# Hybrid HGRN and Mamba-2 block with convolutional gated feed-forward

A Trainium2 kernel in Tile, and a series of changes to it. Each change is traced through the code, then its result is given.

The kernel runs one transformer-style block on 528 tokens, 16 meta tokens and 512 sequence tokens, with features on the partitions. `ahead` loads weight chunks into three-buffer tags of `wp` and splits each into `hi` and `lo`; `product` then forms three products per block, each as two matmuls, into two-bank PSUM tiles of `pj`. Two groups of Mamba heads run first, then eight calls of `hgrn_head`, then the output projection, the 22 steps of paired `conv3` calls and the down projection. Almost every SBUF intermediate takes a slot of tag `g` in `gp`, 2,112 bytes wide, which is released after the last access to its tile. Semaphores are generated from the tile accesses, so data dependencies and slot releases order the engines.

## The inputs

The reference program's inputs, by name, type and shape:

~~~text
x: float32 [1, 512, 1024]
meta_tokens: float32 [16, 1024]
norm1_w: float32 [1, 1024]
w_in: float32 [1, 1024, 6672]
hg_lb_logits: float32 [2, 1024]
hg_norm_w: float32 [1, 1024]
m2_conv_w: float32 [1, 4, 1536]
m2_conv_b: float32 [1, 1536]
m2_dt_bias: float32 [1, 16]
m2_a_log: float32 [1, 16]
m2_d: float32 [1, 16]
m2_norm_w: float32 [1, 1024]
w_out: float32 [1, 2048, 1024]
norm2_w: float32 [1, 1024]
ffn_w_up: float32 [1, 1024, 5632]
ffn_conv_w: float32 [1, 3, 5632]
ffn_conv_b: float32 [1, 5632]
ffn_w_down: float32 [1, 2816, 1024]
final_norm_w: float32 [1024]
~~~

## The kernel

This version passes the check below.

~~~python
from contextlib import ExitStack
import concourse.bass as bass
import concourse.tile as tile
from concourse import mybir
from concourse._compat import with_exitstack
F32 = mybir.dt.float32
F32R = mybir.dt.float32r
I32 = mybir.dt.int32
AF = mybir.ActivationFunctionType
ALU = mybir.AluOpType
PSUM = bass.MemoryType.PSUM
DRAM = bass.MemoryType.DRAM
P = 128
SEQ = 512
META = 16
NT = META + SEQ
T0 = META - 2
NB = 4
DM = 1024
KD = DM // P
FF = 2816
KF = FF // P
NH = 8
MH = 16
EPS = 1e-6
HALF = 272
O = 512 - HALF
C_N1 = 0
C_LA = C_N1 + KD
C_LB = C_LA + NH
C_HN = C_LB + NH
C_CW = C_HN + NH
C_CB = C_CW + 48
C_D = C_CB + 12
C_MN = C_D + 8
C_N2 = C_MN + 8
C_FW = C_N2 + KD
C_FB = C_FW + 132
C_FN = C_FB + 44
C_BI = C_FN + KD
C_AL = C_BI + MH
C_ALL = C_AL + MH
GBUFS = 67
@with_exitstack
def tile_block(ctx: ExitStack, tc: tile.TileContext, xT, w_in, w_dt, w_out, w_up, w_down,
               par, consts, consti, out, dbg=None):
    nc = tc.nc
    V, A, G, PE = nc.vector, nc.scalar, nc.gpsimd, nc.tensor
    cp = ctx.enter_context(tc.tile_pool(name="cp", bufs=1))
    wp = ctx.enter_context(tc.tile_pool(name="wp", bufs=3))
    gp = ctx.enter_context(tc.tile_pool(name="gp", bufs=GBUFS))
    sp = ctx.enter_context(tc.tile_pool(name="sp", bufs=2))
    pj = ctx.enter_context(tc.tile_pool(name="pj", bufs=2, space=PSUM))
    px = ctx.enter_context(tc.tile_pool(name="px", bufs=4, space=PSUM))
    dp = ctx.enter_context(tc.tile_pool(name="dp", bufs=1, space=DRAM))
    def slot(name, n=NT, dtype=F32, parts=P):
        return gp.tile([parts, n], dtype, tag="g", name=name)
    def bank(name):
        return px.tile([P, 512], F32, tag="px", name=name)
    def banks2(name):
        return pj.tile([P, 1024], F32, tag="pj", name=name)
    def dump(name, ap):
        if dbg is not None and name in dbg:
            nc.sync.dma_start(dbg[name], ap)
    def bc(ap, n):
        return ap.unsqueeze(len(ap.shape)).broadcast_to(list(ap.shape) + [n])
    def blk(b):
        return (0, META) if b == 0 else (META + (b - 1) * P, META + b * P)
    pt = cp.tile([P, C_ALL], F32, name="pt")
    cf = cp.tile([P, 3, P], F32, name="cf")
    maskA = cp.tile([P, P], I32, name="maskA")
    def col(c):
        return pt[:, c:c + 1]
    ident, ones, maskC = cf[:, 0, :], cf[:, 1, :], cf[:, 2, :]
    eps = cp.tile([P, 1], F32, name="eps")
    V.memset(eps, EPS)
    QT, FT, IT, GT, ZT, XT, BT, CT = 0, 8, 16, 24, 32, 40, 48, 50
    order = [BT, CT, XT, XT + 1, XT + 2, XT + 3, BT + 1, CT + 1, XT + 4, XT + 5, XT + 6, XT + 7]
    order += [ZT + j for j in range(8)]
    for h in range(NH):
        order += [FT + h, QT + h, IT + h]
    order += [GT + h for h in range(NH)]
    chunks = [(("in", j), w_in[j], KD) for j in order]
    oorder = [(0, 1), (1, 1), (0, 0), (1, 0)]
    for j in range(2, KD):
        oorder += [(j, 1), (j, 0)]
    chunks += [(("out", j, s), w_out[j][:, s * KD * P:(s + 1) * KD * P], KD) for j, s in oorder]
    for j in range(KF):
        chunks += [(("up", j), w_up[j], KD), (("up", KF + j), w_up[KF + j], KD)]
    for j in range(KD):
        chunks += [(("dn", j, k0), w_down[j][:, k0 * P:(k0 + kc) * P], kc) for k0, kc in ((0, 8), (8, 8), (16, 6))]
    wdone = {}
    wnext = [0]
    def ahead(n, split=1):
        while wnext[0] < min(n, len(chunks)):
            key, src, kc = chunks[wnext[0]]
            name = "_".join(map(str, key))
            with tc.high_priority(offset=100000):
                raw = wp.tile([P, KD * P], F32, tag="raw", name=f"raw_{name}")
                hi = wp.tile([P, KD * P], F32R, tag="whi", name=f"whi_{name}")
                lo = wp.tile([P, KD * P], F32R, tag="wlo", name=f"wlo_{name}")
                step = kc * P // split
                for c in range(0, kc * P, step):
                    d = slice(c, c + step)
                    nc.sync.dma_start(raw[:, d], src[:, d])
                    A.activation(hi[:, d], raw[:, d], AF.Copy)
                    G.tensor_tensor(lo[:, d], raw[:, d], hi[:, d].bitcast(F32), ALU.subtract)
            wdone[key] = (hi, lo)
            wnext[0] += 1
    used = [0]
    def weights(*key):
        used[0] += 1
        ahead(used[0] + 2)
        return wdone.pop(key)
    def product(groups, xh, xl, t0, nk, k0=0):
        for k in range(len(xh)):
            first, last = k0 + k == 0, k0 + k == nk - 1
            for ps, (hi, lo) in groups:
                wh, wl = hi[:, k * P:(k + 1) * P], lo[:, k * P:(k + 1) * P]
                for w, x, s, e in ((wh, xh[k], first, False), (wh, xl[k], False, False), (wl, xh[k], False, last)):
                    for a0, a1 in ((t0, HALF), (HALF, NT)):
                        PE.matmul(ps[:, O + a0:O + a1], w, x[:, a0:a1], start=s, stop=e)
    uh, ul, xt = [], [], []
    for k in range(KD):
        t = slot(f"x{k}")
        if k == 0:
            ahead(1, split=4)
            nc.scalar.dma_start(pt[:], par)
        nc.sync.dma_start(t[:], xT[:, k, :])
        if k == 1:
            ahead(2)
        xt.append(t)
    nc.scalar.dma_start(cf[:], consts)
    wdt = cp.tile([P, KD * 16], F32, name="wdt")
    nc.scalar.dma_start(wdt[:], w_dt)
    nc.scalar.dma_start(maskA[:], consti)
    acc = None
    for k in range(KD):
        hi, lo = slot(f"u{k}_hi", dtype=F32R), slot(f"u{k}_lo", dtype=F32R)
        A.activation(hi[:], xt[k][:], AF.Copy, scale=col(C_N1 + k))
        V.scalar_tensor_tensor(lo[:], xt[k][:], col(C_N1 + k), hi[:].bitcast(F32), ALU.mult, ALU.subtract)
        uh.append(hi)
        ul.append(lo)
        sq = slot(f"sq{k}")
        if k % 2:
            A.activation(sq[:], xt[k][:], AF.Square)
        else:
            G.tensor_tensor(sq[:], xt[k][:], xt[k][:], ALU.mult)
        if acc is None:
            acc = sq
        else:
            V.tensor_tensor(acc[:], acc[:], sq[:], ALU.add)
    first = [banks2("pj_b0"), banks2("pj_c0")]
    w0 = [weights("in", BT), weights("in", CT)]
    product(list(zip(first, w0)), uh, ul, 0, KD)
    rstd1 = slot("rstd1")
    for n, (a0, a1) in enumerate(((0, HALF), (HALF, NT))):
        p = bank(f"psn{n}")
        PE.matmul(p[:, 0:a1 - a0], ones, acc[:, a0:a1], start=True, stop=True)
        A.activation(rstd1[:, a0:a1], p[:, 0:a1 - a0], AF.Ln, bias=eps[:], scale=1.0 / DM)
    A.activation(rstd1[:], rstd1[:], AF.Exp, scale=-0.5)
    count = [2]
    def proj(j, t0=0, ps=None):
        if ps is None:
            assert order[count[0]] == j
            count[0] += 1
            w = weights("in", j)
            ps = banks2(f"pj{j}")
            product([(ps, w)], uh, ul, t0, KD)
        r = slot(f"pr{j}")
        with tc.high_priority(offset=100000):
            V.tensor_tensor(r[:, t0:], ps[:, O + t0:O + NT], rstd1[:, t0:], ALU.mult)
        return r
    wdp = cp.tile([P, KD, P], F32R, name="wdp")
    G.memset(wdp[:].bitcast(F32), 0.0)
    wd3 = wdt[:].rearrange("p (k m) -> p k m", k=KD)
    A.activation(wdp[:, :, 0:16], wd3, AF.Copy)
    V.tensor_tensor(wdp[:, :, 32:48], wd3, wdp[:, :, 0:16].bitcast(F32), ALU.subtract)
    dtx = slot("dtx", parts=MH)
    dtl = slot("dtl", parts=MH)
    for n, (a0, a1) in enumerate(((0, HALF), (HALF, NT))):
        p = bank(f"psd{n}")
        for k in range(KD):
            PE.matmul(p[:, 0:a1 - a0], wdp[:, k, :], uh[k][:, a0:a1], start=k == 0, stop=False)
            PE.matmul(p[:, 0:a1 - a0], wdp[:, k, :], ul[k][:, a0:a1], start=False, stop=k == KD - 1)
        A.activation(dtl[:, a0:a1], p[32:32 + MH, 0:a1 - a0], AF.Copy)
        V.tensor_tensor(dtx[:, a0:a1], p[0:MH, 0:a1 - a0], dtl[:, a0:a1], ALU.add)
    V.tensor_tensor(dtx[:], dtx[:], rstd1[0:MH, :], ALU.mult)
    pst = bank("pst")
    for b in range(NB + 1):
        a0, a1 = blk(b)
        PE.transpose(pst[0:a1 - a0, b * MH:(b + 1) * MH], dtx[:, a0:a1], ident[0:MH, 0:MH])
    dm = cp.tile([P, 4, NB + 1, MH], F32, name="dm")
    x_, e_, z_, p_ = dm[:, 0], dm[:, 1], dm[:, 2], dm[:, 3]
    dt = cp.tile([P, NB + 1, MH], F32, name="dt")
    da = cp.tile([P, NB + 1, MH], F32, name="da")
    acm = cp.tile([P, NB + 1, MH], F32, name="acm")
    V.memset(x_[:, 0, :], 0.0)
    V.tensor_tensor(x_[0:META, 0, :], pst[0:META, 0:MH], pt[0:META, C_BI:C_BI + MH], ALU.add)
    V.tensor_tensor(x_[:, 1:], pst[:, MH:].rearrange("p (b h) -> p b h", h=MH)[:, 0:NB],
                    pt[:, C_BI:C_BI + MH].unsqueeze(1).broadcast_to([P, NB, MH]), ALU.add)
    V.scalar_tensor_tensor(e_, x_, -1.0, x_, ALU.mult, ALU.min)
    A.activation(e_, e_, AF.Exp)
    V.tensor_scalar(z_, e_, 2.0, None, ALU.add)
    V.reciprocal(z_, z_)
    V.tensor_tensor(z_, z_, e_, ALU.mult)
    V.tensor_tensor(e_, z_, z_, ALU.mult)
    V.tensor_scalar(p_, e_, 2.0 / 17, None, ALU.mult)
    for n in (15, 13, 11, 9, 7, 5, 3):
        V.scalar_tensor_tensor(p_, p_, 2.0 / n, e_, ALU.add, ALU.mult)
    V.scalar_tensor_tensor(p_, p_, 2.0, z_, ALU.add, ALU.mult)
    V.scalar_tensor_tensor(dt[:], x_, 0.0, p_, ALU.max, ALU.add)
    na = cp.tile([P, MH], F32, name="na")
    A.activation(na[:], pt[:, C_AL:C_AL + MH], AF.Exp)
    V.scalar_tensor_tensor(da[:], dt[:], -1.0, na[:].unsqueeze(1).broadcast_to([P, NB + 1, MH]), ALU.mult, ALU.mult)
    psa = bank("psa")
    NA = (NB + 1) * MH
    PE.matmul(psa[:, 0:MH], maskC[0:META, :], da[0:META, 0, :], start=True, stop=True)
    PE.matmul(psa[:, MH:NA], maskC, da[:, 1:, :], start=True, stop=True)
    PE.matmul(psa[:, NA:NA + MH], ones[0:META, :], da[0:META, 0, :], start=True, stop=True)
    PE.matmul(psa[:, NA + MH:NA + NB * MH], ones, da[:, 1:NB, :], start=True, stop=True)
    V.tensor_copy(acm[:], psa[:, 0:NA].rearrange("p (b h) -> p b h", h=MH))
    dec = cp.tile([P, NB, MH], F32, name="dec")
    dtd = cp.tile([P, NB, MH], F32, name="dtd")
    pl3 = psa[:, NA:NA + NB * MH].rearrange("p (b h) -> p b h", h=MH)
    V.tensor_tensor(dtd[:], pl3, acm[:, 0:NB, :], ALU.subtract)
    V.tensor_scalar(dtd[:], dtd[:], 0.0, None, ALU.min)
    A.activation(dec[:], pl3, AF.Exp)
    A.activation(dtd[:], dtd[:], AF.Exp)
    V.tensor_tensor(dtd[:], dtd[:], dt[:, 0:NB, :], ALU.mult)
    psr, psr0 = bank("psr"), bank("psr0")
    PE.transpose(psr0[0:MH, 0:META], acm[0:META, 0, :], ident[0:META, 0:META])
    for b in range(NB):
        PE.transpose(psr[0:MH, b * P:(b + 1) * P], acm[:, b + 1, :], ident)
    acr = slot("acr", parts=MH)
    V.tensor_copy(acr[:, 0:META], psr0[0:MH, 0:META])
    V.tensor_copy(acr[:, META:], psr[0:MH, :])
    acum_d = dp.tile([MH, NT], F32, name="acum_d")
    nc.sync.dma_start(acum_d[:], acr[:])
    abs_ = {}
    def load_ab(g):
        for h in range(8 * g, 8 * g + 8):
            abs_[h] = slot(f"ab{h}")
            nc.gpsimd.dma_start(abs_[h][:], acum_d[h:h + 1, :].partition_broadcast(P))
    load_ab(0)
    lbm = cp.tile([P, 3 * NH], F32, name="lbm")
    la, lb2 = pt[:, C_LA:C_LA + NH], pt[:, C_LB:C_LB + NH]
    mx, ea, eb = lbm[:, 0:NH], lbm[:, NH:2 * NH], lbm[:, 2 * NH:3 * NH]
    V.tensor_tensor(mx, la, lb2, ALU.max)
    V.tensor_tensor(ea, la, mx, ALU.subtract)
    V.tensor_tensor(eb, lb2, mx, ALU.subtract)
    A.activation(lbm[:, NH:3 * NH], lbm[:, NH:3 * NH], AF.Exp)
    V.tensor_tensor(eb, eb, ea, ALU.add)
    V.reciprocal(eb, eb)
    lbt = cp.tile([P, 2 * NH], F32, name="lbt")
    V.tensor_tensor(lbt[:, 0:NH], ea, eb, ALU.mult)
    V.tensor_scalar(lbt[:, NH:2 * NH], lbt[:, 0:NH], -1.0, 1.0, ALU.mult, ALU.add)
    def conv4(j, ps=None):
        r = proj(XT + j, ps=ps)
        c = slot(f"cv{j}")
        A.activation(c[:], r[:], AF.Identity, bias=col(C_CB + j), scale=col(C_CW + 36 + j))
        for s in (1, 2, 3):
            V.scalar_tensor_tensor(c[:, s:], r[:, 0:NT - s], col(C_CW + (3 - s) * 12 + j), c[:, s:],
                                   ALU.mult, ALU.add)
        A.activation(c[:], c[:], AF.Silu)
        return c
    ys = [None] * 8
    bts, cts, cbms, xdts, sss = {}, {}, {}, {}, {}
    def mamba_inputs(g):
        bts[g] = conv4(8 + g, first[0] if g == 0 else None)
        cts[g] = conv4(10 + g, first[1] if g == 0 else None)
        for t in range(4):
            ys[4 * g + t] = conv4(4 * g + t)
    def mamba_states(g):
        bt, ct, xs = bts[g], cts[g], ys[4 * g:4 * g + 4]
        cbm = slot(f"cbm{g}")
        psc, psm = bank(f"psc{g}"), bank(f"psm{g}")
        G.memset(cbm[:, 0:META], 0.0)
        PE.matmul(psm[0:META, 0:META], bt[:, 0:META], ct[:, 0:META], start=True, stop=True)
        for b in range(1, NB + 1):
            a0, a1 = blk(b)
            PE.matmul(psc[:, a0 - META:a1 - META], bt[:, a0:a1], ct[:, a0:a1], start=True, stop=True)
        V.tensor_tensor(cbm[0:META, 0:META], psm[0:META, 0:META], maskC[0:META, 0:META], ALU.mult)
        V.tensor_tensor(cbm[:, META:].rearrange("p (b i) -> p b i", b=NB),
                        psc[:].rearrange("p (b i) -> p b i", b=NB),
                        maskC.unsqueeze(1).broadcast_to([P, NB, P]), ALU.mult)
        btk = slot(f"btk{g}", 512)
        psb = bank(f"psb{g}")
        for b in range(NB):
            a0, a1 = blk(b)
            PE.transpose(psb[0:a1 - a0, b * P:(b + 1) * P], bt[:, a0:a1], ident)
        A.activation(btk[0:META, 0:P], psb[0:META, 0:P], AF.Copy)
        A.activation(btk[:, P:], psb[:, P:], AF.Copy)
        hs_ = slice(8 * g, 8 * g + 8)
        def h8(ap):
            return ap.rearrange("p (h d) -> p h d", h=8)
        xdt, ss = [], []
        for b in range(NB + 1):
            a0, a1 = blk(b)
            n = a1 - a0
            psx = bank(f"psx{g}_{b}")
            for t in range(4):
                PE.transpose(psx[0:n, t * P:(t + 1) * P], xs[t][:, a0:a1], ident)
            d = slot(f"xdt{g}_{b}", 512)
            V.tensor_tensor(h8(d[0:n, :]), h8(psx[0:n, :]), bc(dt[0:n, b, hs_], 64), ALU.mult)
            xdt.append(d)
            if b == NB:
                break
            d = slot(f"xdc{g}_{b}", 512)
            V.tensor_tensor(h8(d[0:n, :]), h8(psx[0:n, :]), bc(dtd[0:n, b, hs_], 64), ALU.mult)
            psu = bank(f"psu{g}_{b}")
            PE.matmul(psu[:], btk[0:n, b * P:(b + 1) * P], d[0:n, :], start=True, stop=True)
            s = slot(f"ss{g}_{b}", 512)
            if b == 0:
                A.activation(s[:], psu[:], AF.Copy)
            else:
                G.tensor_tensor(h8(s[:]), h8(ss[-1][:]), bc(dec[:, b, hs_], 64), ALU.mult)
                V.tensor_tensor(s[:], s[:], psu[:], ALU.add)
            ss.append(s)
        cbms[g], xdts[g], sss[g] = cbm, xdt, ss
    def mamba_heads(g):
        ct, cbm, xdt, ss = cts[g], cbms[g], xdts[g], sss[g]
        psym = bank(f"psym{g}")
        for t in range(4):
            psy = bank(f"psy{g}_{t}")
            for e in range(2):
                hg = 2 * t + e
                h = 8 * g + hg
                ab = abs_[h]
                L = slot(f"L{h}")
                for b in range(NB + 1):
                    a0, a1 = blk(b)
                    a0 = max(a0, T0)
                    V.tensor_scalar(L[:, a0:a1], ab[:, a0:a1], acm[:, b, h:h + 1], 0.0,
                                    ALU.subtract, ALU.min)
                A.activation(L[:, T0:], L[:, T0:], AF.Exp)
                A.activation(ab[:, META:], ab[:, META:], AF.Exp)
                V.tensor_tensor(L[:, T0:], L[:, T0:], cbm[:, T0:], ALU.mult)
                G.tensor_tensor(ab[:, META:], ab[:, META:], ct[:, META:], ALU.mult)
                q0 = 64 * e
                hc = slice(64 * hg, 64 * hg + 64)
                PE.matmul(psym[q0:q0 + 64, 2 * t:2 * t + 2], xdt[0][0:META, hc], L[0:META, T0:META],
                          start=True, stop=True)
                for b in range(1, NB + 1):
                    a0, a1 = blk(b)
                    dst = psy[q0:q0 + 64, a0 - META:a1 - META]
                    PE.matmul(dst, xdt[b][:, hc], L[:, a0:a1], start=True, stop=False)
                    PE.matmul(dst, ss[b - 1][:, hc], ab[:, a0:a1], start=False, stop=True)
            y = ys[4 * g + t]
            dcol = col(C_D + 4 * g + t)
            V.scalar_tensor_tensor(y[:, T0:META], y[:, T0:META], dcol, psym[:, 2 * t:2 * t + 2],
                                   ALU.mult, ALU.add)
            V.scalar_tensor_tensor(y[:, META:], y[:, META:], dcol, psy[:], ALU.mult, ALU.add)
            dump(f"y{4 * g + t}", y[:])
    obh, obl = [], []
    def mamba_norm(g):
        acc = None
        for j in range(4 * g, 4 * g + 4):
            z = proj(ZT + j, T0)
            A.activation(z[:, T0:], z[:, T0:], AF.Silu)
            y = ys[j]
            G.tensor_tensor(y[:, T0:], y[:, T0:], z[:, T0:], ALU.mult)
            A.activation(z[:, T0:], y[:, T0:], AF.Square)
            if acc is None:
                acc = z
            else:
                G.tensor_tensor(acc[:, T0:], acc[:, T0:], z[:, T0:], ALU.add)
        p0, p1 = bank(f"pg{g}"), bank(f"pgm{g}")
        PE.matmul(p0[:], ones, acc[:, META:], start=True, stop=True)
        PE.matmul(p1[:, 0:2], ones, acc[:, T0:META], start=True, stop=True)
        r = slot(f"rg{g}")
        A.activation(r[:, T0:META], p1[:, 0:2], AF.Ln, bias=eps[:], scale=1.0 / 512)
        A.activation(r[:, META:], p0[:], AF.Ln, bias=eps[:], scale=1.0 / 512)
        A.activation(r[:, T0:], r[:, T0:], AF.Exp, scale=-0.5)
        for j in range(4 * g, 4 * g + 4):
            y = ys[j]
            V.scalar_tensor_tensor(y[:, T0:], y[:, T0:], col(C_MN + j), r[:, T0:], ALU.mult, ALU.mult)
            hi, lo = slot(f"ob{j}_hi", dtype=F32R), slot(f"ob{j}_lo", dtype=F32R)
            A.activation(hi[:, T0:], y[:, T0:], AF.Copy)
            G.tensor_tensor(lo[:, T0:], y[:, T0:], hi[:, T0:].bitcast(F32), ALU.subtract)
            dump(f"ob{j}", y[:])
            obh.append(hi)
            obl.append(lo)
    mamba_inputs(0)
    mamba_states(0)
    mamba_heads(0)
    load_ab(1)
    mamba_inputs(1)
    mamba_states(1)
    mamba_heads(1)
    mamba_norm(0)
    mamba_norm(1)
    bS = cp.tile([P, NT], F32, name="bS")
    G.memset(bS[:], 0.0)
    G.memset(bS[:].rearrange("p (c t) -> p c t", t=16)[:, :, 15:16], 1.0)
    bP = [cp.tile([P, NT], F32, name=f"bP{i}") for i in range(2)]
    sc_t = [cp.tile([P, 512], F32, name=f"sc{i}") for i in range(2)]
    scm_t = [cp.tile([META, 2], F32, name=f"scm{i}") for i in range(2)]
    dd_t = [cp.tile([P, 36], F32, name=f"dd{i}") for i in range(2)]
    rq_t = [cp.tile([P, 2, 33], F32, name=f"rq{i}") for i in range(2)]
    for i in range(2):
        for t in (bP[i], sc_t[i], scm_t[i], dd_t[i]):
            G.memset(t[:], 0.0)
        G.memset(rq_t[i][:], 1.0)
    gb = cp.tile([P, 6, 32], F32, name="gb")
    G.memset(gb[:], 0.0)
    for i, n in enumerate((8, 4, 2)):
        G.memset(gb[:, i, :].rearrange("p (a c) -> p a c", c=n)[:, :, 0:1], 1.0)
        G.memset(gb[:, 3 + i, :].rearrange("p (a c) -> p a c", c=n)[:, :, n - 1:n], 1.0)
    def ch(ap):
        return ap.rearrange("p (c t) -> p c t", t=16)
    def vw(ap, n, lo):
        return ap.rearrange("p (a t) -> p a t", t=n)[:, :, lo:lo + n // 2].rearrange("p a (c t) -> p a c t", t=16)
    os_ = []
    def hgrn_head(h):
        i = h % 2
        f = proj(FT + h)
        A.activation(f[:], f[:], AF.Sigmoid)
        V.tensor_scalar(f[:], f[:], lbt[:, NH + h:NH + h + 1], lbt[:, h:h + 1], ALU.mult, ALU.add)
        q = proj(QT + h, T0)
        A.activation(q[:, T0:], q[:, T0:], AF.Silu)
        v = proj(IT + h)
        k = slot(f"k{h}")
        V.tensor_scalar(k[:], f[:], -1.0, 1.0, ALU.mult, ALU.add)
        V.tensor_copy(ch(bP[i][:])[:, :, 0:1], ch(f[:])[:, :, 0:1])
        pp = slot(f"pp{h}")
        V.tensor_tensor_scan(pp[:], f[:], bP[i][:], 0.0, ALU.mult, ALU.max)
        sf = slot(f"sf{h}")
        G.memset(sf[:, NT - 1:NT], 1.0)
        V.tensor_tensor_scan(sf[:, 0:NT - 1][:, ::-1], f[:, 1:NT][:, ::-1], bS[:, 0:NT - 1][:, ::-1], 1.0,
                             ALU.mult, ALU.max)
        V.tensor_tensor(q[:, T0:], q[:, T0:], pp[:, T0:], ALU.mult)
        V.tensor_tensor(k[:], k[:], sf[:], ALU.mult)
        dd, rq = dd_t[i], rq_t[i]
        V.tensor_copy(dd[:, 1:34].unsqueeze(2), ch(pp[:])[:, :, 15:16])
        V.reciprocal(rq[:, 0, 1::2], dd[:, 2:34:2])
        V.reciprocal(rq[:, 1, 0::2], dd[:, 1:34:2])
        sd = sp.tile([P, 6, 32], F32, tag="sd", name=f"sd{h}")
        for n in range(3):
            V.tensor_tensor_scan(sd[:, n, :], dd[:, 1:33], gb[:, n, :], 0.0, ALU.mult, ALU.max)
            V.tensor_tensor_scan(sd[:, 3 + n, ::-1], dd[:, 3:35][:, ::-1], gb[:, 3 + n, ::-1], 0.0,
                                 ALU.mult, ALU.max)
        d128 = sp.tile([P, NB], F32, tag="d128", name=f"d128_{h}")
        V.tensor_tensor(d128[:], sd[:, 0, 7::8], dd[:, 9:34:8], ALU.mult)
        qA, kA = slot(f"qA{h}", 512), slot(f"kA{h}")
        q_ = q[:, META:]
        k_ = k[:, META:]
        V.tensor_tensor(ch(qA[:]), ch(q_), bc(rq[:, 0, 1:], 16), ALU.mult)
        G.tensor_tensor(ch(kA[:]), ch(k[:]), bc(rq[:, 1, :], 16), ALU.mult)
        q128, k128 = slot(f"qS{h}", 512), slot(f"kS{h}", 384)
        V.tensor_tensor(ch(q128[:]), ch(q_), bc(sd[:, 0, :], 16), ALU.mult)
        G.tensor_tensor(ch(k128[:]), ch(k_[:, 0:384]), bc(sd[:, 3, 0:24], 16), ALU.mult)
        qB, kB, qC, kC = (slot(f"{n}{h}", 256) for n in ("qB", "kB", "qC", "kC"))
        def part(i, n, lo):
            return bc(sd[:, i, :].rearrange("p (a c) -> p a c", c=n)[:, :, lo:lo + n // 2], 16)
        def packed(t, c):
            return t[:].rearrange("p (a c t) -> p a c t", c=c, t=16)
        V.tensor_tensor(packed(qB, 2), vw(q_, 64, 32), part(2, 4, 2), ALU.mult)
        V.tensor_tensor(packed(kB, 2), vw(k_, 64, 0), part(5, 4, 0), ALU.mult)
        V.tensor_tensor(packed(qC, 4), vw(q_, 128, 64), part(1, 8, 4), ALU.mult)
        V.tensor_tensor(packed(kC, 4), vw(k_, 128, 0), part(4, 8, 0), ALU.mult)
        pv, pk, pm = bank(f"pv{h}"), bank(f"pk{h}"), bank(f"pm{h}")
        PE.transpose(pm[0:META, 0:P], v[:, 0:META], ident)
        for b in range(1, NB + 1):
            a0, a1 = blk(b)
            PE.transpose(pv[:, (b - 1) * P:b * P], v[:, a0:a1], ident)
        PE.transpose(pm[0:META, P:2 * P], k[:, 0:META], ident)
        for b in range(1, NB):
            PE.transpose(pk[:, (b - 1) * P:b * P], k128[:, (b - 1) * P:b * P], ident)
        vk0 = sp.tile([META, 2 * P], F32, tag="vk0", name=f"vk0_{h}")
        vt, kt = slot(f"vt{h}", 512), slot(f"kt{h}", 384)
        A.activation(vk0[:], pm[0:META, 0:2 * P], AF.Copy)
        A.activation(vt[:], pv[:], AF.Copy)
        A.activation(kt[:], pk[:, 0:384], AF.Copy)
        pS = bank(f"pS{h}")
        S = slot(f"S{h}", 512)
        PE.matmul(pS[:, 0:P], vk0[:, P:2 * P], vk0[:, 0:P], start=True, stop=True)
        for b in range(1, NB):
            PE.matmul(pS[:, b * P:(b + 1) * P], kt[:, (b - 1) * P:b * P], vt[:, (b - 1) * P:b * P],
                      start=True, stop=True)
        A.activation(S[:, 0:P], pS[:, 0:P], AF.Copy)
        for b in range(1, NB):
            V.scalar_tensor_tensor(S[:, b * P:(b + 1) * P], S[:, (b - 1) * P:b * P], d128[:, b - 1:b],
                                   pS[:, b * P:(b + 1) * P], ALU.mult, ALU.add)
        sc, scm = sc_t[i], scm_t[i]
        pa, pb = bank(f"pa{h}"), bank(f"pb{h}")
        PE.matmul(pm[0:META, 256:258], kA[:, 0:META], q[:, T0:META], start=True, stop=True)
        for b in range(NB):
            c = b * P
            PE.matmul(pa[:, c:c + P], kA[:, META + c:META + c + P], qA[:, c:c + P], start=True, stop=True)
        for b in range(NB):
            c, d = b * P, slice(b * 64, (b + 1) * 64)
            PE.matmul(pb[0:64, c:c + 64], kC[:, d], qC[:, d], start=True, stop=True)
            PE.matmul(pb[64:128, c:c + 64], kB[:, d], qB[:, d], start=True, stop=True)
        V.copy_predicated(scm[:], maskA[0:META, T0:META], pm[0:META, 256:258])
        s3 = sc[:].rearrange("p (b r) -> p b r", b=NB)
        V.copy_predicated(s3, maskA[:].unsqueeze(1).broadcast_to([P, NB, P]), pa[:].rearrange("p (b r) -> p b r", b=NB))
        b3 = pb[:].rearrange("p (b r) -> p b r", b=NB)
        V.tensor_copy(s3[0:64, :, 64:128], b3[0:64, :, 0:64])
        V.tensor_copy(s3[0:32, :, 32:64], b3[64:96, :, 0:32])
        V.tensor_copy(s3[64:96, :, 96:128], b3[96:128, :, 32:64])
        po = bank(f"po{h}")
        PE.matmul(pm[:, 288:290], vk0[:, 0:P], scm[:], start=True, stop=True)
        for b in range(1, NB + 1):
            c = (b - 1) * P
            PE.matmul(po[:, c:c + P], vt[:, c:c + P], sc[:, c:c + P], start=True, stop=False)
            PE.matmul(po[:, c:c + P], S[:, c:c + P], q128[:, c:c + P], start=False, stop=True)
        o = slot(f"o{h}")
        A.activation(o[:, T0:META], pm[:, 288:290], AF.Copy)
        A.activation(o[:, META:], po[:], AF.Copy)
        dump(f"o{h}", o[:])
        os_.append(o)
    rs_d = dp.tile([NH, NT], F32, name="rs_d")
    def hgrn_norm(h0):
        p0, p1 = bank(f"ph{h0}"), bank(f"phm{h0}")
        for e in range(4):
            o = os_[h0 + e]
            sq = slot(f"osq{h0 + e}")
            A.activation(sq[:, T0:], o[:, T0:], AF.Square)
            PE.matmul(p0[32 * e:32 * e + 32, :], ones[:, 0:32], sq[:, META:], start=True, stop=True)
            PE.matmul(p1[32 * e:32 * e + 32, 0:2], ones[:, 0:32], sq[:, T0:META], start=True, stop=True)
        r = slot(f"rh{h0}")
        A.activation(r[:, T0:META], p1[:, 0:2], AF.Ln, bias=eps[:], scale=1.0 / P)
        A.activation(r[:, META:], p0[:], AF.Ln, bias=eps[:], scale=1.0 / P)
        A.activation(r[:, T0:], r[:, T0:], AF.Exp, scale=-0.5)
        for e in range(4):
            h = h0 + e
            o = os_[h]
            nc.gpsimd.dma_start(rs_d[h:h + 1, T0:], r[32 * e:32 * e + 1, T0:])
            rb = slot(f"rb{h}")
            nc.gpsimd.dma_start(rb[:, T0:], rs_d[h:h + 1, T0:].partition_broadcast(P))
            V.scalar_tensor_tensor(o[:, T0:], o[:, T0:], col(C_HN + h), rb[:, T0:], ALU.mult, ALU.mult)
    for h in range(NH):
        hgrn_head(h)
        if h % 4 == 3:
            hgrn_norm(h - 3)
    oah, oal = [], []
    for h in range(NH):
        o = os_[h]
        sg = proj(GT + h, T0)
        A.activation(sg[:, T0:], sg[:, T0:], AF.Silu)
        V.tensor_tensor(o[:, T0:], o[:, T0:], sg[:, T0:], ALU.mult)
        hi, lo = slot(f"oa{h}_hi", dtype=F32R), slot(f"oa{h}_lo", dtype=F32R)
        A.activation(hi[:, T0:], o[:, T0:], AF.Copy)
        V.tensor_tensor(lo[:, T0:], o[:, T0:], hi[:, T0:].bitcast(F32), ALU.subtract)
        dump(f"oa{h}", o[:])
        oah.append(hi)
        oal.append(lo)
    hs, u2h, u2l = [], [], []
    pos = {}
    acc = None
    for j, s in oorder:
        w = weights("out", j, s)
        if s:
            pos[j] = banks2(f"pout{j}")
            product([(pos[j], w)], obh, obl, T0, 2 * KD)
            continue
        product([(pos[j], w)], oah, oal, T0, 2 * KD, KD)
        xr = slot(f"xr{j}")
        nc.scalar.dma_start(xr[:, T0:], xT[:, j, T0:])
        V.tensor_tensor(xr[:, T0:], xr[:, T0:], pos[j][:, O + T0:O + NT], ALU.add)
        dump(f"h{j}", xr[:])
        hs.append(xr)
        hi, lo = slot(f"u2h{j}", dtype=F32R), slot(f"u2l{j}", dtype=F32R)
        A.activation(hi[:, T0:], xr[:, T0:], AF.Copy, scale=col(C_N2 + j))
        V.scalar_tensor_tensor(lo[:, T0:], xr[:, T0:], col(C_N2 + j), hi[:, T0:].bitcast(F32),
                               ALU.mult, ALU.subtract)
        u2h.append(hi)
        u2l.append(lo)
        sq = slot(f"hsq{j}")
        A.activation(sq[:, T0:], xr[:, T0:], AF.Square)
        if acc is None:
            acc = sq
        else:
            V.tensor_tensor(acc[:, T0:], acc[:, T0:], sq[:, T0:], ALU.add)
    rstd2 = slot("rstd2")
    def second_norm():
        for n, (a0, a1) in enumerate(((T0, HALF), (HALF, NT))):
            p = bank(f"psn2_{n}")
            PE.matmul(p[:, 0:a1 - a0], ones, acc[:, a0:a1], start=True, stop=True)
            A.activation(rstd2[:, a0:a1], p[:, 0:a1 - a0], AF.Ln, bias=eps[:], scale=1.0 / DM)
        A.activation(rstd2[:, T0:], rstd2[:, T0:], AF.Exp, scale=-0.5)
    def conv3(j):
        w = weights("up", j)
        ps = banks2(f"pup{j}")
        product([(ps, w)], u2h, u2l, T0, KD)
        if j == 0:
            second_norm()
        r = slot(f"fr{j}")
        V.tensor_tensor(r[:, T0:], ps[:, O + T0:O + NT], rstd2[:, T0:], ALU.mult)
        c = slot(f"fc{j}", 512)
        A.activation(c[:], r[:, META:], AF.Identity, bias=col(C_FB + j), scale=col(C_FW + 88 + j))
        for s in (1, 2):
            V.scalar_tensor_tensor(c[:], r[:, META - s:NT - s], col(C_FW + (2 - s) * 44 + j), c[:],
                                   ALU.mult, ALU.add)
        return c
    ah, al = [], []
    for j in range(KF):
        c = conv3(j)
        A.activation(c[:], c[:], AF.Silu)
        c2 = conv3(KF + j)
        V.tensor_tensor(c2[:], c2[:], c[:], ALU.mult)
        hi, lo = slot(f"ac{j}_hi", 512, F32R), slot(f"ac{j}_lo", 512, F32R)
        A.activation(hi[:], c2[:], AF.Copy)
        V.tensor_tensor(lo[:], c2[:], hi[:].bitcast(F32), ALU.subtract)
        ah.append(hi)
        al.append(lo)
    def down(ps, ws, d):
        for (hi, lo), k0, kc in ws:
            for k in range(kc):
                wh, wl = hi[:, k * P:(k + 1) * P], lo[:, k * P:(k + 1) * P]
                xh, xl = ah[k0 + k][:, d], al[k0 + k][:, d]
                PE.matmul(ps, wh, xh, start=k0 + k == 0, stop=False)
                PE.matmul(ps, wh, xl, start=False, stop=False)
                PE.matmul(ps, wl, xh, start=False, stop=k0 + k == KF - 1)
    acc = slot("facc", 512)
    for j in range(KD):
        ws = [(weights("dn", j, k0), k0, kc) for k0, kc in ((0, 8), (8, 8), (16, 6))]
        hh = hs[j]
        sq = slot(f"fsq{j}", 512) if j else acc
        for d in ([slice(0, 512)] if j < KD - 1 else [slice(0, 256), slice(256, 512)]):
            n = d.stop - d.start
            dh = slice(META + d.start, META + d.stop)
            ps = bank(f"pdn{j}_{d.start}")
            down(ps[:, 0:n], ws, d)
            V.tensor_tensor(hh[:, dh], hh[:, dh], ps[:, 0:n], ALU.add)
            A.activation(sq[:, d], hh[:, dh], AF.Square)
            if j:
                V.tensor_tensor(acc[:, d], acc[:, d], sq[:, d], ALU.add)
            if j < KD - 1:
                continue
            p = bank(f"psn3_{d.start}")
            PE.matmul(p[:, 0:n], ones, acc[:, d], start=True, stop=True)
            r = slot(f"rstd3_{d.start}", n)
            A.activation(r[:], p[:, 0:n], AF.Ln, bias=eps[:], scale=1.0 / DM)
            A.activation(r[:], r[:], AF.Exp, scale=-0.5)
            for k in range(KD):
                V.scalar_tensor_tensor(hs[k][:, dh], hs[k][:, dh], col(C_FN + k), r[:], ALU.mult, ALU.mult)
                (nc.sync if k % 2 else nc.scalar).dma_start(out[k * P:(k + 1) * P, d], hs[k][:, dh])
def layout(x, meta_tokens, norm1_w, w_in, hg_lb_logits, hg_norm_w, m2_conv_w, m2_conv_b, m2_dt_bias,
           m2_a_log, m2_d, m2_norm_w, w_out, norm2_w, ffn_w_up, ffn_conv_w, ffn_conv_b, ffn_w_down,
           final_norm_w):
    import numpy as np
    c = np.ascontiguousarray
    def tiles(w):
        K, M = w.shape
        return c(w.reshape(K // P, P, M // P, P).transpose(2, 1, 0, 3)).reshape(M // P, P, K)
    def cols(v):
        return v.reshape(-1, P).T
    wi = w_in[0]
    h = np.concatenate([meta_tokens, x[0]], axis=0)
    main = 6656
    par = [cols(norm1_w[0]), cols(hg_lb_logits[0]), cols(hg_lb_logits[1]), cols(hg_norm_w[0])]
    par += [cols(m2_conv_w[0, k]) for k in range(4)] + [cols(m2_conv_b[0])]
    par += [cols(np.repeat(m2_d[0], 64)), cols(m2_norm_w[0]), cols(norm2_w[0])]
    par += [cols(ffn_conv_w[0, k]) for k in range(3)] + [cols(ffn_conv_b[0]), cols(final_norm_w)]
    par += [np.tile(m2_dt_bias, (P, 1)), np.tile(m2_a_log, (P, 1))]
    i = np.arange(P)
    consts = np.zeros((P, 3, P), np.float32)
    consts[:, 0] = np.eye(P)
    consts[:, 1] = 1.0
    consts[:, 2] = i[:, None] <= i[None, :]
    consti = ((i[:, None] // 32 == i[None, :] // 32) & (i[:, None] <= i[None, :])).astype(np.int32)
    return {
        "xT": c(h.T.reshape(KD, P, NT).transpose(1, 0, 2)),
        "w_in": tiles(wi[:, :main]),
        "w_dt": c(wi[:, main:].reshape(KD, P, MH).transpose(1, 0, 2)).reshape(P, KD * MH),
        "w_out": tiles(w_out[0]),
        "w_up": tiles(ffn_w_up[0]),
        "w_down": tiles(ffn_w_down[0]),
        "par": c(np.concatenate(par, axis=1)),
        "consts": consts,
        "consti": consti,
    }
_INS = ["xT", "w_in", "w_dt", "w_out", "w_up", "w_down", "par", "consts", "consti"]
def kernel(**inputs):
    import numpy as _np
    import concourse.bacc as _bacc
    import concourse.tile as _tile
    from concourse import mybir as _mybir
    from concourse.bass_utils import run_bass_kernel_spmd as _run
    laid = layout(**{k: _np.asarray(v) for k, v in inputs.items()})
    nc = _bacc.Bacc("TRN2", target_bir_lowering=False, num_devices=1)
    arrays, args = {}, []
    for name in _INS:
        a = laid[name]
        arrays[f"in_{name}_dram"] = a
        args.append(nc.dram_tensor(f"in_{name}_dram", a.shape, _mybir.dt.from_np(a.dtype), kind="ExternalInput").ap())
    args.append(nc.dram_tensor("out_0_dram", (DM, SEQ), F32, kind="ExternalOutput").ap())
    with _tile.TileContext(nc, schedule_with_timeline_sim=True) as tc:
        tile_block(tc, *args)
    r = _run(nc, [arrays], core_ids=[0])
    got = r.results[0]["out_0_dram"]
    return _np.ascontiguousarray(got.T).reshape(1, SEQ, DM)
~~~

## The check

Each version is built for the chip and then run in the instruction-level simulator with its race detector on. The run must end, and the outputs must be finite and agree with the reference within bounds. A version can fail by a data race (a PSUM bank conflict among them), a semaphore race, a deadlock, NaN or inf, wrong values, a read of memory that it has not written, or a refusal by the build. The simulator fills memory that was never written with NaN and refuses most reads of bytes that still belong to an earlier tile. Tile gives a tile its slot at its first write; tiles of one tag take their slots in the order in which the code first writes them, while other ready work may be reordered; a deadlock over slots is found when the kernel is built.

## Change 1, to the kernel above

~~~diff
--- before.py
+++ after.py
@@ -167,7 +167,7 @@
             w = weights("in", j)
             ps = banks2(f"pj{j}")
             product([(ps, w)], uh, ul, t0, KD)
-        r = slot(f"pr{j}")
+        r = gp.tile([P, NT], F32, tag="pr", name=f"pr{j}", bufs=6)
         with tc.high_priority(offset=100000):
             V.tensor_tensor(r[:, t0:], ps[:, O + t0:O + NT], rstd1[:, t0:], ALU.mult)
         return r
@@ -390,11 +390,11 @@
     mamba_heads(1)
     mamba_norm(0)
     mamba_norm(1)
-    bS = cp.tile([P, NT], F32, name="bS")
+    bS = slot("bS")
     G.memset(bS[:], 0.0)
     G.memset(bS[:].rearrange("p (c t) -> p c t", t=16)[:, :, 15:16], 1.0)
-    bP = [cp.tile([P, NT], F32, name=f"bP{i}") for i in range(2)]
-    sc_t = [cp.tile([P, 512], F32, name=f"sc{i}") for i in range(2)]
+    bP = [slot(f"bP{i}") for i in range(2)]
+    sc_t = [slot(f"sc{i}", 512) for i in range(2)]
     scm_t = [cp.tile([META, 2], F32, name=f"scm{i}") for i in range(2)]
     dd_t = [cp.tile([P, 36], F32, name=f"dd{i}") for i in range(2)]
     rq_t = [cp.tile([P, 2, 33], F32, name=f"rq{i}") for i in range(2)]
~~~

The change gives the `proj` results their own six-buffer tag `pr` in `gp`, and moves `bS`, `bP` and `sc_t` from `cp` into slots of tag `g`. Two things are to be checked: whether the `pr` buffers and the 67 `g` slots fit in SBUF beside `cp`, `wp` and `sp`, and whether `g` can hold `bS`, `bP` and `sc_t` through every `hgrn_head` without a deadlock.

Rounded up to 32 bytes each, the tiles left in `cp` take 12,736 bytes per partition. `wp` has three tags of three 4,096-byte buffers, 36,864. `gp` has 67 slots of `g` and six of `pr`, each 528 × 4 = 2,112 bytes, 154,176 together. `sp` takes 2 × (768 + 32 + 1,024) = 3,648. The sum is 207,424. The Trainium skill's page "SBUF — State Buffer" leaves about 208 KiB after the DMA scratch, so all four pools fit.

During `hgrn_head`, `uh` and `ul` hold 16 slots of `g`, `rstd1` one, `obh` and `obl` 16, and `bS`, `bP` and `sc_t` five: 38. The last head finds seven earlier `o` tiles and writes 15 of its own, from `k` to `o`. With all of them alive the count is 60 of 67, while `f`, `q` and `v` use three of the six `pr` buffers; `mamba_norm` before it needs two, for `acc` and one `z`.

`hgrn_norm` after it has at most 38, eight `o`, four `osq`, one `rh` and four `rb`: 55. Slots are requested in code order, so every request is met, and the five tiles keep their zeros until the last head has read them.

Verdict: it passes the check.

Result: the version passed the check.

## Change 2, on top of change 1

~~~diff
--- before.py
+++ after.py
@@ -131,7 +131,7 @@
             ahead(2)
         xt.append(t)
     nc.scalar.dma_start(cf[:], consts)
-    wdt = cp.tile([P, KD * 16], F32, name="wdt")
+    wdt = slot("wdt", KD * 16)
     nc.scalar.dma_start(wdt[:], w_dt)
     nc.scalar.dma_start(maskA[:], consti)
     acc = None
@@ -171,8 +171,8 @@
         with tc.high_priority(offset=100000):
             V.tensor_tensor(r[:, t0:], ps[:, O + t0:O + NT], rstd1[:, t0:], ALU.mult)
         return r
-    wdp = cp.tile([P, KD, P], F32R, name="wdp")
-    G.memset(wdp[:].bitcast(F32), 0.0)
+    wdp = wp.tile([P, KD * P], F32R, tag="whi", name="wdp")[:].rearrange("p (k m) -> p k m", k=KD)
+    G.memset(wdp.bitcast(F32), 0.0)
     wd3 = wdt[:].rearrange("p (k m) -> p k m", k=KD)
     A.activation(wdp[:, :, 0:16], wd3, AF.Copy)
     V.tensor_tensor(wdp[:, :, 32:48], wd3, wdp[:, :, 0:16].bitcast(F32), ALU.subtract)
~~~

The change places `wdt` in a slot of tag `g` and `wdp` in a buffer of the weight tag `whi`, seen through a rearranged view. Two things are to be checked: whether `whi` can serve `wdp` between the chunks that `ahead` loads without a deadlock, and whether the memset through `wdp.bitcast(F32)` zeroes every column that the `psd` matmuls read and no later write fills.

Before `wdp`, the code writes four tiles of `whi`: `ahead` has loaded the chunks `BT`, `CT`, `XT` and `XT + 1`. The tag has three buffers, so `XT + 1` waits for the first `product`. That product reads only `BT`, `CT`, `uh` and `ul`, and its end frees two buffers: one goes to `XT + 1`, the next to `wdp`. The tag then holds `XT`, `XT + 1` and `wdp`, three of three. The last readers of `wdp` are the `psd` matmuls, which need `uh`, `ul` and a `px` bank and no later chunk. The next chunk, `XT + 2`, is first written inside the first `proj` that calls `weights`, after those matmuls in the code. `wdp` therefore frees its buffer for it, and no circle forms. `wdt` is one of the 34 slots of `g` asked for up to its last read, and the tag has 67.

The view of `wdp` has 8 × 128 columns, all 1,024 of the tile, and `G.memset(wdp.bitcast(F32), 0.0)` covers them at the same element size. Later writes fill columns 0:16 and 32:48 of each `k`. Columns 16:32 and 48:128 keep the zeros, and the matmuls on `wdp[:, k, :]` follow all three writes by data dependency.

Verdict: it passes the check.

Result: the version passed the check.

## Change 3, on top of change 2

~~~diff
--- before.py
+++ after.py
@@ -40,7 +40,7 @@
 C_BI = C_FN + KD
 C_AL = C_BI + MH
 C_ALL = C_AL + MH
-GBUFS = 67
+GBUFS = 61
 @with_exitstack
 def tile_block(ctx: ExitStack, tc: tile.TileContext, xT, w_in, w_dt, w_out, w_up, w_down,
                par, consts, consti, out, dbg=None):
~~~

The change lowers `GBUFS`, the number of slots of tag `g`, from 67 to 61. Two things are to be checked: whether 61 slots carry `hgrn_head` and `hgrn_norm` while `uh`, `ul`, `obh`, `obl`, `os_`, `bS`, `bP` and `sc_t` are held, and whether they carry the `conv3` loop while `hs`, `u2h`, `u2l` and `rstd2` are held and `ah` and `al` grow.

In `hgrn_head`, `uh` and `ul` hold 16 slots, `rstd1` one, `obh` and `obl` 16, and `bS`, `bP` and `sc_t` five: 38. The last head adds seven earlier `o` tiles and 15 of its own, 60; `f`, `q` and `v` sit in `pr`. `hgrn_norm` reaches at most 38 + 8 + 9 = 55. Both fit in 61.

In the `conv3` loop, `hs`, `u2h`, `u2l` and `rstd2` hold 25. At j = 17, `ah` and `al` hold 34 more, `fc17` makes 60, and `c2 = conv3(KF + j)` writes `fr39`, the 61st. The activation that writes `fc39` needs a 62nd.

`fr39` is released only by the operations that build `fc39`, and `fc17` only by the multiply with `c2`, which is `fc39`. `ah`, `al` and `hs` wait for `down`, and `rstd2` for later `conv3` calls. `u2h` and `u2l` wait for the product into `pup43`. The two `pj` buffers can take `pup18` and `pup40`, but freeing them means writing `fr18` and `fr40`, whose slots come after `fc39`. `pup19` never starts, so the circle is closed and the build deadlocks.

Verdict: it deadlocks.

Result: the version deadlocked.

~~~text
DeadlockException: Deadlock detected!
Tile fc39_8169 (needed by I-8170, InstActivation from kernel.py::592) is waiting for a slot of tag 'g' of pool 'gp' (bufs=61); all of that tag's slots are held by ac0_hi_5998, ac0_lo_5999, ac10_hi_7278, ac10_lo_7279, ac11_hi_7406, ac11_lo_7407, ac12_hi_7534, ac12_lo_7535, ac13_hi_7662, ac13_lo_7663, ac14_hi_7790, ac14_lo_7791, ac15_hi_7918, ac15_lo_7919, ac16_hi_8046, ac16_lo_8047, ac1_hi_6126, ac1_lo_6127, ac2_hi_6254, ac2_lo_6255, ac3_hi_6382, ac3_lo_6383, ac4_hi_6510, ac4_lo_6511, ac5_hi_6638, ac5_lo_6639, ac6_hi_6766, ac6_lo_6767, ac7_hi_6894, ac7_lo_6895, ac8_hi_7022, ac8_lo_7023, ac9_hi_ [cut]
Tile pup19_8312 (needed by I-8313, InstMatmult from kernel.py::122) is waiting for a slot of tag 'pj' of pool 'pj' (bufs=2); all of that tag's slots are held by pup18_8184, pup40_8246.
[cut]
~~~

## Change 4, on top of change 2

~~~diff
--- before.py
+++ after.py
@@ -390,11 +390,11 @@
     mamba_heads(1)
     mamba_norm(0)
     mamba_norm(1)
-    bS = slot("bS")
+    bS = cp.tile([P, NT], F32, name="bS")
     G.memset(bS[:], 0.0)
     G.memset(bS[:].rearrange("p (c t) -> p c t", t=16)[:, :, 15:16], 1.0)
-    bP = [slot(f"bP{i}") for i in range(2)]
-    sc_t = [slot(f"sc{i}", 512) for i in range(2)]
+    bP = [cp.tile([P, NT], F32, name=f"bP{i}") for i in range(2)]
+    sc_t = [cp.tile([P, 512], F32, name=f"sc{i}") for i in range(2)]
     scm_t = [cp.tile([META, 2], F32, name=f"scm{i}") for i in range(2)]
     dd_t = [cp.tile([P, 36], F32, name=f"dd{i}") for i in range(2)]
     rq_t = [cp.tile([P, 2, 33], F32, name=f"rq{i}") for i in range(2)]
~~~

The change moves `bS`, `bP` and `sc_t` from slots of tag `g` back to tiles of their own in `cp`. Two things are to be checked: whether `cp` with these tiles fits in SBUF beside the `g` and `pr` buffers of `gp`, `wp` and `sp`, and whether the zeros set once in `bP` and `sc_t` persist wherever each `hgrn_head` reads without writing.

The pools are opened in the order `cp`, `wp`, `gp`, `sp`. With sizes rounded up to 32 bytes, `cp` holds 8,128 bytes per partition of constants and small tiles, and now also `bS` with 2,112, `bP` with 4,224 and `sc_t` with 4,096: 18,560. `wp` takes 9 × 4,096 = 36,864. `gp` keeps 67 slots of `g` and six of `pr`, 73 × 2,112 = 154,176. Together that is 209,600.

The Trainium skill's page "SBUF — State Buffer" gives 224 KiB per partition less 16 KiB of DMA scratch, 212,992 bytes, so at most 3,392 remain. `sp` has two buffers each of `sd` (768), `d128` (16, rounded to 32) and `vk0` (1,024): 3,648. It does not fit.

The zeros would persist, because a tile of `cp` keeps its own place. A head overwrites only column 0 of each 16 in `bP[i]`, and in `sc_t[i]` only masked positions and fixed blocks. The build is refused at `sp` all the same, before any instruction runs.

Verdict: the build refuses it.

Result: the version was refused by the build.

~~~text
ValueError: Not enough space for pool "sp" with 3.5625 kb per partition, max_allocated=0 in MemoryType.SB. There was 3.15625 kb per partition left
  Pool allocated at kernel.py:52
  line 691, in kernel: tile_block(tc, *args)
~~~

## Change 5, to the kernel above

~~~diff
--- before.py
+++ after.py
@@ -167,7 +167,7 @@
             w = weights("in", j)
             ps = banks2(f"pj{j}")
             product([(ps, w)], uh, ul, t0, KD)
-        r = slot(f"pr{j}")
+        r = gp.tile([P, NT], F32, tag="pr", name=f"pr{j}", bufs=6)
         with tc.high_priority(offset=100000):
             V.tensor_tensor(r[:, t0:], ps[:, O + t0:O + NT], rstd1[:, t0:], ALU.mult)
         return r
~~~

The change gives the tiles that `proj` returns their own tag `pr` in `gp`, with six buffers, and leaves `GBUFS` at 67. Two things are to be checked: whether six `pr` buffers cover the tiles held at once in `mamba_norm` and `hgrn_head`, and whether the added buffers fit in SBUF beside the 67 `g` slots, `cp`, `wp` and `sp`.

In `mamba_norm` the first `z` becomes `acc` and lives until the `ones` matmuls, while each later `z` is added to it and ends: two tiles of `pr`. In `conv4`, `r` is one tile, and `sg` after the heads is one. In `hgrn_head` the tiles `f`, `q` and `v` are live together: three. Six buffers cover each of these.

`cp` still holds `bS`, `bP` and `sc_t`, 2,112 + 4,224 + 4,096 = 10,432 bytes per partition, `wdp` with 4,096, `wdt` with 512 and 8,128 of smaller tiles: 23,168. `wp` takes 9 × 4,096 = 36,864. The Trainium skill's page "SBUF — State Buffer" leaves 208 KiB, 212,992 bytes, beside the DMA scratch, so at most 152,960 remain when `gp` is placed.

`gp` needs 67 slots of `g` at 2,112 bytes, 141,504, and six buffers of `pr`, 12,672: 154,176. It is at least 1,216 bytes too large. `sp`, with 3,648 bytes, would have no room either, but it is opened after `gp`, so the build is refused at `gp`.

Verdict: the build refuses it.

Result: the version was refused by the build.

~~~text
ValueError: Not enough space for pool "gp" with 150.5625 kb per partition, max_allocated=0 in MemoryType.SB. There was 149.21875 kb per partition left
  Pool allocated at kernel.py:51
  line 691, in kernel: tile_block(tc, *args)
~~~

## Change 6, on top of change 1

~~~diff
--- before.py
+++ after.py
@@ -131,7 +131,7 @@
             ahead(2)
         xt.append(t)
     nc.scalar.dma_start(cf[:], consts)
-    wdt = cp.tile([P, KD * 16], F32, name="wdt")
+    wdt = slot("wdt", KD * 16)
     nc.scalar.dma_start(wdt[:], w_dt)
     nc.scalar.dma_start(maskA[:], consti)
     acc = None
@@ -167,7 +167,7 @@
             w = weights("in", j)
             ps = banks2(f"pj{j}")
             product([(ps, w)], uh, ul, t0, KD)
-        r = gp.tile([P, NT], F32, tag="pr", name=f"pr{j}", bufs=6)
+        r = slot(f"pr{j}")
         with tc.high_priority(offset=100000):
             V.tensor_tensor(r[:, t0:], ps[:, O + t0:O + NT], rstd1[:, t0:], ALU.mult)
         return r
~~~

The change moves `wdt` from `cp` to a slot of tag `g` and returns the `proj` results from tag `pr` to `g`. Two things are to be checked: whether the slot of `wdt` stays its own until both writes into `wdp` have read it, and whether 67 `g` slots hold the `proj` results together with `bS`, `bP`, `sc_t` and the other tiles of `hgrn_head`.

`wdt` gets its slot at `nc.scalar.dma_start(wdt[:], w_dt)`, which writes all 128 columns. Its readers are `A.activation(wdp[:, :, 0:16], wd3, AF.Copy)` and the `V.tensor_tensor` that fills `wdp[:, :, 32:48]`; the slot is released only after every access to the tile. Up to those lines tag `g` has been asked for eight `x` tiles, `wdt`, 24 tiles `u{k}_hi`, `u{k}_lo` and `sq{k}`, and `rstd1`: 34 of 67. No slot has to be reused by then, and data dependency puts both reads after the DMA.

In `hgrn_head` the tiles held from outside are `uh` and `ul` (16), `rstd1` (1), `obh` and `obl` (16), and `bS`, `bP` and `sc_t` (5): 38. The last head finds seven earlier `o` tiles. It writes `f`, `q` and `v` from `proj` and 15 more from `k` to `o`. With all alive at once the count is 38 + 7 + 18 = 63, below 67.

`hgrn_norm` follows with eight `o`, four `osq`, one `rh` and four `rb` on at most the 38, 55 slots, so each request in code order is met.

Verdict: it passes the check.

Result: the version passed the check.

## Change 7, to the kernel above

~~~diff
--- before.py
+++ after.py
@@ -131,7 +131,7 @@
             ahead(2)
         xt.append(t)
     nc.scalar.dma_start(cf[:], consts)
-    wdt = cp.tile([P, KD * 16], F32, name="wdt")
+    wdt = slot("wdt", KD * 16)
     nc.scalar.dma_start(wdt[:], w_dt)
     nc.scalar.dma_start(maskA[:], consti)
     acc = None
@@ -167,7 +167,7 @@
             w = weights("in", j)
             ps = banks2(f"pj{j}")
             product([(ps, w)], uh, ul, t0, KD)
-        r = slot(f"pr{j}")
+        r = gp.tile([P, NT], F32, tag="pr", name=f"pr{j}", bufs=6)
         with tc.high_priority(offset=100000):
             V.tensor_tensor(r[:, t0:], ps[:, O + t0:O + NT], rstd1[:, t0:], ALU.mult)
         return r
~~~

The change moves `wdt` from `cp` to a slot of tag `g` and gives the `proj` results their own tag `pr` with six buffers. Two things are to be checked: whether `cp` without `wdt`, the 67 `g` slots, the `pr` buffers, `wp` and `sp` together fit in SBUF, and whether six `pr` buffers cover the tiles live at once in `mamba_norm` and `hgrn_head`.

The pools are opened as `cp`, `wp`, `gp`, `sp`. Without `wdt`, and with sizes rounded up to 32 bytes, `cp` holds `bS` (2,112 bytes per partition), `bP` (4,224), `sc_t` (4,096), `wdp` (4,096) and 8,128 of smaller tiles: 22,656. `wp` has three tags of three 4,096-byte buffers, 36,864. A partition has 224 KiB, and 16 KiB of that is DMA scratch, which leaves 212,992 bytes and so at most 153,472 for `gp`.

`gp` has 67 slots of `g` and six buffers of `pr`, each 528 × 4 = 2,112 bytes: 73 × 2,112 = 154,176. That exceeds the space by at least 704 bytes. Moving `wdt` saved its 512 bytes in `cp` and costs none in `gp`, where the 67 slots are counted already, but the six `pr` buffers add 12,672.

The number of `pr` buffers itself is enough: `mamba_norm` holds `acc` and one `z`, and `hgrn_head` holds `f`, `q` and `v`. `sp` needs 3,648 bytes more and would not fit either, but `gp` is placed first, so the build stops there.

Verdict: the build refuses it.

Result: the version was refused by the build.

~~~text
ValueError: Not enough space for pool "gp" with 150.5625 kb per partition, max_allocated=0 in MemoryType.SB. There was 149.71875 kb per partition left
  Pool allocated at kernel.py:51
  line 691, in kernel: tile_block(tc, *args)
~~~
